# A change to a kernel

A Trainium2 kernel in Tile. Each change is traced through the code before it is run; then its result is given, and at the end why.

## The inputs

From the reference program:

~~~python
D_MODEL = 2048
BATCH = 1
SEQ = 256
DEPTH = 2
N_MIXERS = 2
N_CONV_LAYERS = (DEPTH + N_MIXERS - 1) // N_MIXERS
N_ATTN_LAYERS = DEPTH // N_MIXERS
CONV_WIDTH = 31
DIFF_HEADS = 8
DIFF_HEAD_DIM = D_MODEL // (2 * DIFF_HEADS)
DIFF_V_DIM = 2 * DIFF_HEAD_DIM
D_FF = 4 * D_MODEL
ROPE_THETA = 10000.0
Q_BLOCK = 128
DEEPNORM_ALPHA = (2.0 * DEPTH) ** 0.25
DEEPNORM_BETA = (8.0 * DEPTH) ** -0.25
LN_EPS = 1e-5
RMS_EPS = 1e-5
LAMBDA_PARAM_STD = 0.1
MAX_POS_OFFSET = 1024
kernel_name = "hybrid_conformer_conv_diff_attn_deepnorm_adaln"
~~~

The reference program's inputs, by name, type and shape:

~~~text
x: float32 [1, 256, 2048]
c: float32 [1, 2048]
positions: int32 [1, 256]
ada_w: float32 [2, 2048, 12288]
ada_b: float32 [2, 12288]
ln_mix_g: float32 [2, 2048]
ln_mix_b: float32 [2, 2048]
ln_ffn_g: float32 [2, 2048]
ln_ffn_b: float32 [2, 2048]
conv_pw1_w: float32 [1, 2048, 4096]
conv_pw1_b: float32 [1, 4096]
conv_dw_w: float32 [1, 31, 2048]
conv_dw_b: float32 [1, 2048]
conv_ln_g: float32 [1, 2048]
conv_ln_b: float32 [1, 2048]
conv_pw2_w: float32 [1, 2048, 2048]
conv_pw2_b: float32 [1, 2048]
attn_qkv_w: float32 [1, 2048, 6144]
attn_lq1: float32 [1, 128]
attn_lk1: float32 [1, 128]
attn_lq2: float32 [1, 128]
attn_lk2: float32 [1, 128]
attn_subln_g: float32 [1, 256]
attn_o_w: float32 [1, 2048, 2048]
mlp_w1: float32 [2, 2048, 8192]
mlp_b1: float32 [2, 8192]
mlp_w2: float32 [2, 8192, 2048]
mlp_b2: float32 [2, 2048]
~~~

## The kernel

This version passes the check below. Parts that the changes do not touch are left out, as marked.

~~~python
import math
from contextlib import ExitStack
import numpy as np
import concourse.bass as bass
import concourse.tile as tile
from concourse import mybir
from concourse._compat import with_exitstack
from concourse.masks import make_identity
F32 = mybir.dt.float32
F32R = mybir.dt.float32r
I32 = mybir.dt.int32
AF = mybir.ActivationFunctionType
# ... lines 13 to 15 left out
P = 128
D = 2048
S = 256
NT = S // P
KC = D // P
DFF = 4 * D
NG = 512
CW = 31
PAD = CW - 1
HD = 128
DEPTH = 2
# ... lines 27 to 33 stand in the diff
EXTRA = ({}, {}, {}, {14: "D"}, {13: "D", 15: "D"},
         {0: "P", 2: "D", 4: "P", 6: "D", 8: "P", 10: "P", 12: "D", 14: "P"})
ADA_CONV = "DPDDPDDPDDPD"
FILL = (1, 1, 2, 2)
ADA_MLP = 66
ADA_WO = 8
ADA_T2 = 16
# ... lines 41 to 47 stand in the diff
M1 = (3,17)
LATE_AT = 7
GF_USE = (2,0,1,1)
ACT_B = (0, 2)
ACT_Q = (0,2)
# ... lines 53 to 58 left out
N_RAW = 4
N_SP = 4
# ... lines 61 to 75 left out
def trunk(
    ctx: ExitStack,
    tc: tile.TileContext,
    x, c, positions, ada_w, ada_b, ln_mix_g, ln_mix_b, ln_ffn_g, ln_ffn_b,
    conv_pw1_w, conv_pw1_b, conv_dw_w, conv_dw_b, conv_ln_g, conv_ln_b,
    conv_pw2_w, conv_pw2_b, attn_qkv_w, attn_lq1, attn_lk1, attn_lq2, attn_lk2,
    attn_subln_g, attn_o_w, mlp_w1, mlp_b1, mlp_w2, mlp_b2, inv_freq, out,
):
    nc = tc.nc
    const = ctx.enter_context(tc.tile_pool(name="const", bufs=1))
    big = ctx.enter_context(tc.tile_pool(name="big", bufs=1))
    wraw = ctx.enter_context(tc.tile_pool(name="wraw", bufs=N_RAW))
    wsp = ctx.enter_context(tc.tile_pool(name="wsp", bufs=N_SP))
    work = ctx.enter_context(tc.tile_pool(name="work", bufs=2))
# ... lines 90 to 92 left out
    araw = early.enter_context(tc.tile_pool(name="araw", bufs=2))
    econv = early.enter_context(tc.tile_pool(name="econv", bufs=1))
    late = {}
    ps_mm = ctx.enter_context(tc.tile_pool(name="ps_mm", bufs=4, space=PSUM))
    ps_tp = [early.enter_context(tc.tile_pool(name="ps_tp", bufs=3, space=PSUM))]
    ps_ada = early.enter_context(tc.tile_pool(name="ps_ada", bufs=1, space=PSUM))
    def tp_tile(name):
        return ps_tp[0].tile([P, 512], F32, tag="tp", name=name)
    def mm_bank(name):
        return ps_mm.tile([P, NG], F32, tag="mm", name=name)
# ... lines 103 to 108 left out
    def inv_sqrt(dst, src, n):
        nc.gpsimd.tensor_tensor(dst, src, neg_half.broadcast_to([P, n]), op=ALU.pow)
    def load_rows(rows_list, name, queue=None):
        rt = work.tile([P, P], F32, tag="S", name=f"rows_{name}", bufs=3)
        o = 0
        for r in rows_list:
            (queue or nc.scalar).dma_start(rt[o:o + r.shape[0], :], r)
# ... lines 116 to 149 left out
    def tick(n=1):
        ticks[0] += n
        due = [f for d, f in put_off if d <= ticks[0]]
        put_off[:] = [(d, f) for d, f in put_off if d > ticks[0]]
        for f in due:
            f()
        flush()
    def flush():
        while trailing:
            trailing.pop(0)()
# ... lines 160 to 163 left out
    def ada_raw(name):
        homes = {"first": ("own", "own", ux[:, :2048], ux[:, 2048:], conv_x[:, :2048]), "own": ("own",),
                 "conv": ("own", "weights"), "pw2": ("own", ux[:, 2048:], "own", conv_x[:, :2048])}[n_raw[1]]
        home = homes[n_raw[0] % len(homes)]
# ... lines 168 to 175 left out
    def slice_tiles(i, v, f0, nf):
        n0, w = (v * KC + f0) * P, nf * P
        per = 2048 // w
# ... lines 179 to 185 left out
    def ada_slice_dve_steps(i, v, f0, nf, m, first=True):
        st = {}
        load, per, w = slice_tiles(i, v, f0, nf)
# ... lines 189 to 221 left out
    def ada_slice_steps(i, v, f0, nf, m, first=False, apart=False):
        st = {}
        load, per, w = slice_tiles(i, v, f0, nf)
# ... lines 225 to 235 left out
        def step(a):
# ... lines 237 to 239 left out
            if a == 0:
                st["ps"] = ps_ada.tile([P, NG], F32, tag="ada", name=f"aps_{i}_{v}_{f0}")[:, :w]
            for kc in range(a * per, (a + 1) * per):
                r = 32 * (kc % 4)
                nc.tensor.matmul(st["ps"][r:r + 32, :], lhsT=condr[:, kc, :], rhs=wv[:, kc % per, :],
                                 start=(kc < 4), stop=(kc >= KC - 4))
# ... lines 246 to 256 left out
    def ada_both_steps(i, f0, nf, ms):
# ... lines 258 to 261 left out
        per = 2048 // wt
        av = ada_w[i].rearrange("(kc p) n -> p kc n", p=P)
        def load(b, k=None):
            t = ada_raw(f"aw_{i}_b{k}_{f0}_{b}")
            tv = t.rearrange("p (j n) -> p j n", n=wt)
            for n, (v, _) in enumerate(ms):
                if k in (None, n):
                    n0 = (v * KC + f0) * P
# ... lines 270 to 282 left out
                st["ps"] = [t[:, :wt]] if join else [t, tp_tile(f"apsb_{i}_{f0}")]
# ... lines 284 to 312 left out
    def ada_steps(i, v, q0=0, m=None):
        st = {}
        c0, nr = q0 * NG, 32 * (4 - q0)
        def step(kc):
            w = wraw.tile([P, 2048], F32, tag="raw", name=f"adaw_{i}_{v}_{kc}")[:, c0:]
# ... lines 318 to 324 left out
            if kc == KC - 1:
                st["m"] = m or mod_tile(i, v)
                def sums():
                    ps = tp_tile(f"adps_{i}_{v}")
# ... lines 329 to 346 left out
    ada_q, items, n_items, limit = [], [], [0, 0], [5]
# ... lines 348 to 367 left out
    def load_ahead():
        while n_items[1] < len(items) and n_items[1] - n_items[0] < limit[0]:
            mode, load, _ = items[n_items[1]]
            if n_raw[1] != mode:
                n_raw[:] = [0, mode]
            load()
            n_items[1] += 1
# ... lines 375 to 377 left out
    def ada_next(n=1):
        for _ in range(n):
            if n_items[0] < n_items[1]:
                items[n_items[0]][2]()
                used(1)
# ... lines 383 to 387 left out
    def pump_ada(n):
        for _ in range(n):
            if ada_q:
                ada_q.pop(0)()
    def need(*ivs):
        assert all(iv in mods for iv in ivs), ivs
    def hT_pair(tag, name):
        hi = big.tile([P, KC, S], F32R, tag=tag + "h", name=name + "_hi")
        lo = big.tile([P, KC, S], F32R, tag=tag + "l", name=name + "_lo")
        return hi, lo
    def put_split(pair, c0, n, s0, ns, src, eng=None, trail=False):
        hi, lo = pair
        h = hi[:, c0:c0 + n, s0:s0 + ns]
        l = lo[:, c0:c0 + n, s0:s0 + ns]
        nc.scalar.copy(h, src)
        def low():
            (eng or nc.vector).tensor_tensor(l, src, h.bitcast(F32), op=ALU.subtract)
        if trail:
            trailing.append(low)
        else:
            low()
    def to_featT(src, pair, mul, add, name, c2s):
        pts = {}
        for c2 in c2s:
            pts[c2] = tp_tile(f"{name}_t{c2}")
            for j in range(2):
                cc = 2 * c2 + j
                for t in range(NT):
                    nc.tensor.transpose(out=pts[c2][:, j * S + t * P: j * S + (t + 1) * P],
                                        in_=src[:, t, cc * P:(cc + 1) * P], identity=ident)
        def rest():
            for c2, pt in pts.items():
                h32 = work.tile([P, 2, S], F32, tag="B", name=f"{name}_h{c2}")
# ... lines 421 to 428 left out
                put_split(pair, 2 * c2, 2, 0, S, h32)
        return rest
    def feat_t(src, pair, mul, add, t, name):
        def block(b):
            pt = tp_tile(f"{name}_t{t}{b}")
            h32 = work.tile([P, 4, P], F32, tag="B", name=f"{name}_h{t}{b}")
            for j in range(4):
                cc = 4 * b + j
                nc.tensor.transpose(out=pt[:, j * P:(j + 1) * P], in_=src[:, t, cc * P:(cc + 1) * P],
# ... lines 438 to 446 left out
            flush()
            put_split(pair, 4 * b, 4, t * P, P, h32, eng=nc.gpsimd if b in POOL_LO else None, trail=True)
        return [lambda b=b: block(b) for b in range(4)] + [flush]
    raws = {}
    def load_raw(src, name):
        raw = wraw.tile([P, 2048], F32, tag="raw", name=f"w_{name}")
# ... lines 453 to 461 stand in the diff
        return [rw[:, q] for q in range(2)]
    def split_raw(rq, name):
        hi = wsp.tile([P, 1024], F32R, tag="whi", name=f"wh_{name}")
# ... lines 465 to 474 stand in the diff
    def mm_parts(pss, pair, parts, kc0, first, last):
        hi, lo = pair
        for a, (wh, wl) in enumerate(parts):
            kc = kc0 + a
            for t in range(NT):
                xh = hi[:, kc, t * P:(t + 1) * P]
                xl = lo[:, kc, t * P:(t + 1) * P]
                nc.tensor.matmul(pss[t], lhsT=xh, rhs=wh, start=(kc == first), stop=False)
                nc.tensor.matmul(pss[t], lhsT=xh, rhs=wl, start=False, stop=False)
                nc.tensor.matmul(pss[t], lhsT=xl, rhs=wh, start=False, stop=(kc == last))
    jobs, halves, split = [], [], []
    def add_group(key, pair, srcs, lead=False, tail=False, pump=None, start=None, pre_t=None, on_t=None,
                  only=None, prep=None, between=None, on_pool=(), bias=None):
        blocks = [[i] for i in range(len(srcs))]
        if lead:
            blocks[:2] = [[0, 1]]
        if tail:
            blocks[-2:] = [[len(srcs) - 2, len(srcs) - 1]]
        per = srcs[0].shape[1]
        for blk in blocks:
# ... lines 495 to 519 stand in the diff
            split.append([(hv[:, a, :], lv[:, a, :]) for a in range(per)])
            if q == 1 and pump is not None:
                pump()
    def run_jobs():
        banks, h = {}, 0
        for n, job in enumerate(jobs):
            if job["start"] is not None:
                job.pop("start")()
                job["start"] = None
            pair = job["pair"]()
            key, nk = job["key"], job["nk"]
            if job["kc0"] == 0:
                banks[key] = [mm_bank(f"{key}_ps{t}") for t in range(NT)]
            pss = banks[key]
            def half(j, t):
                steps = []
                kc0 = job["kc0"] + j * len(split[h])
                for a, (wh, wl) in enumerate(split[h + j]):
                    kc = kc0 + a
                    for tt in t:
                        if job["pre_t"] is not None and kc == 0 and (tt or not job["pre_done"]):
                            for f in job["pre_t"](tt):
                                f()
                        xh = pair[0][:, kc, tt * P:(tt + 1) * P]
                        xl = pair[1][:, kc, tt * P:(tt + 1) * P]
                        if kc == 0 and job["bias"] is not None:
                            for n, (sel, row) in enumerate(job["bias"]()):
                                nc.tensor.matmul(pss[tt], lhsT=sel, rhs=row, start=(n == 0), stop=False)
                        nc.tensor.matmul(pss[tt], lhsT=xh, rhs=wh, start=(kc == 0 and job["bias"] is None),
                                         stop=False)
                        nc.tensor.matmul(pss[tt], lhsT=xh, rhs=wl, start=False, stop=False)
                        nc.tensor.matmul(pss[tt], lhsT=xl, rhs=wh, start=False, stop=(kc == nk - 1))
                        if kc == nk - 1 and job["on_t"] is not None:
                            steps.append(lambda tt=tt: job["on_t"](tt, pss[tt]))
                return steps
            if job["n"] == 2:
                for j in range(2):
                    fetch(h + j + AHEAD)
                    for f in half(j, range(NT)):
# ... lines 559 to 580 stand in the diff
                            tail, feat = [], []
                            if nxt is not None and nxt["pre_t"] is not None:
# ... lines 583 to 600 stand in the diff
        a = 2048 // width
        return [v[:, k0 + i:k0 + i + a, n0:n0 + width] for i in range(0, nk, a)]
    def ln_finish(stats, scale, name):
        mv = small.tile([P, 2], F32, tag="mv", name=f"{name}_mv")
        nc.vector.bn_aggr(mv, stats)
# ... lines 606 to 616 left out
    def normalise(src, t, mv, rs, nb, js=range(4), on_act=False):
        for j in js:
            sl = slice(j * NG, (j + 1) * NG)
            if on_act:
                nc.scalar.activation(src[:, t, sl], src[:, t, sl], AF.Identity, scale=rs, bias=nb)
            else:
                nc.vector.tensor_scalar(src[:, t, sl], src[:, t, sl], mv[:, 0:1], rs, ALU.subtract, ALU.mult)
    def gate_bcast(m, name):
        if late:
            gb = late["pool"].tile([P, D], F32, tag="gb", name=name)
# ... lines 627 to 630 left out
        rows = work.tile([P, P], F32, tag="S", name=f"{name}_r", bufs=3)[:KC, :]
# ... lines 632 to 636 left out
    def bc_row(row, name, bt=None):
        if bt is None:
            bt = work.tile([P, NG], F32, tag="bc_b2", name=name, bufs=1)
# ... lines 640 to 642 left out
    def base_x(g_row, b_row, name, first, step):
        def quarter(q):
            sl = slice(q * NG, (q + 1) * NG)
            gbr = work.tile([P, 2, NG], F32, tag="bc_gb", name=f"{name}_gb{q}", bufs=1)
            gr = bc_row(g_row[sl], f"{name}_g{q}", gbr[:, 0, :])
            if b_row is not None:
                br = bc_row(b_row[sl], f"{name}_b{q}", gbr[:, 1, :])
                nc.gpsimd.tensor_scalar(br, br, ALPHA, 0.0, ALU.mult, ALU.add)
            for t in range(NT):
                nc.gpsimd.tensor_tensor(z[:, t, sl], z[:, t, sl], gr, op=ALU.mult)
                if b_row is not None:
                    nc.gpsimd.tensor_tensor(z[:, t, sl], z[:, t, sl], br, op=ALU.add)
        for q in range(4):
            defer(first + step * q, lambda q=q: quarter(q))
    def base_bias(m, b2, b, name, step):
# ... lines 658 to 662 left out
        rows = work.tile([P, P], F32, tag="S", name=f"{name}_r", bufs=3)[:KC, :]
# ... lines 664 to 694 left out
    XW = 2 * UW - 3
# ... lines 696 to 699 left out
    pw1v = conv_pw1_w[0].rearrange("(kc p) (h n) -> p kc h n", p=P, h=2)
    cs = [{} for _ in range(8)]
    def conv_shift(j, bs=range(4)):
        u = cs[j]["u"].rearrange("p n s -> p (n s)")
        for b in bs:
            for r in range(4):
                dst, src = xs_buf[j % 2][32 * r:32 * r + 32, b, :XW], u[32 * b:32 * b + 32, r:r + XW]
# ... lines 707 to 720 left out
        cs[j]["ps", n] = ps = tp_tile(f"cv_{j}_{n}")
# ... lines 722 to 737 left out
    def conv_stats(j, n):
        ch = 2 * j + n
        for t in range(NT):
            nc.vector.bn_stats(vst[t][:, ch, :], vtok[:, t, ch * P:(ch + 1) * P])
    def glu(j):
# ... lines 743 to 745 left out
        pa = mm_bank(f"pa_{j}")
        pg = mm_bank(f"pg_{j}")
        for cc in range(2):
            for t in range(NT):
# ... lines 750 to 755 left out
        for cc in range(2):
            ch = 2 * j + cc
            sg = work.tile([P, S], F32, tag="S", name=f"sg_{j}_{cc}", bufs=3)
# ... lines 759 to 762 left out
    hT = hT_pair("hT", "h0")
    mul = small.tile([P, KC], F32, tag="hmul", name="h0_mul")
    m_sc, m_sh = mod_tile(0, SC_M), mod_tile(0, SH_M)
    acc_sb = [work.tile([P, NT, NG], F32, tag="bc_gb", name="sums_0", bufs=1)]
    acc_sb += [vtok[:, :, q * NG:(q + 1) * NG] for q in range(4)]
    acc_sb += [work.tile([P, NT, NG], F32, tag="X", name=f"sums_{g}", bufs=3) for g in range(5, NGRP)]
    for g in range(NGRP):
        cs[g]["ut"] = [acc_sb[g][:, t, :] for t in range(NT)]
# ... lines 771 to 776 left out
    def tap_columns():
# ... lines 778 to 784 left out
        for b in range(4):
            for r in range(4):
                n4 = (CW - r + 3) // 4
                dst = wcv[32 * r:32 * r + 32, :, :n4, :, b]
                src = ptv[32 * b:32 * b + 32, :, r::4, :]
                if b:
                    nc.scalar.copy(dst, src)
                else:
                    nc.vector.tensor_copy(dst, src)
        nc.vector.tensor_reduce(eye, ident.rearrange("p (r c) -> p c r", c=32), axis=AX.X, op=ALU.add)
    def other_vectors(n):
        if n == 0:
            adab.append(as_cols(small_rows["adab1"], "adab1"))
        elif n == 1:
            cv.update(lnc=as_cols(small_rows["ln"], "ln"))
        elif n == 2:
            cv.update(b1c=as_cols(small_rows["b1"], "b1"))
        else:
            cv.update(subg=as_cols(small_rows["subg"], "subg"))
            nc.vector.tensor_scalar(cv["subg"], cv["subg"], 1.0 - LAMBDA_INIT, None, ALU.mult)
    engines = mybir.EngineType
    early_pe = tc.manual_schedule(engines={engines.PE})
# ... lines 807 to 813 stand in the diff
            sc, sh = both[:1], both[1:]
            ada_step.append([([], f) for f in both[2]])
            ada_end.append((both[3],))
        else:
            sc = ada_slice_dve_steps(0, SC_M, f0, nf, m_sc)
            sh = ada_slice_steps(0, SH_M, f0, nf, m_sh, True)
            ada_step.append([(sc[1][a], sh[1][a]) for a in range(len(sc[0]))])
            ada_end.append((sc[2], sh[2]))
        pair = [[("first", sc[0][a], None), ("first", sh[0][a], None)] for a in range(len(sc[0]))]
# ... lines 823 to 853 stand in the diff
        fns = later[:]
        later.clear()
        for f in fns:
            f()
    def ada_pair(s):
        rows, sh_step = ada_step[s].pop(0)
        n = len(rows) // 2
        for f in rows[:n]:
            f()
        sh_step()
        def rest():
# ... lines 865 to 870 stand in the diff
        for t in range(NT):
            nc.scalar.activation(z[:, t, sl], z[:, t, sl], AF.Copy, scale=ALPHA)
    def end_ada(s):
        for f in ada_end[s]:
            f()
    def put_h1(s):
        c0 = SLICES[s][0]
        nc.vector.tensor_scalar(mul[:, c0:c0 + 1], m_sc[:, c0:c0 + 1], 1.0, None, ALU.add)
        pt = tp_tile(f"h0_t1_{c0}")
        for t in range(NT):
            nc.tensor.transpose(out=pt[:, t * P:(t + 1) * P], in_=z[:, t, c0 * P:(c0 + 1) * P], identity=ident)
        h32 = work.tile([P, 1, S], F32, tag="B", name=f"h0_h1_{c0}")
        nc.vector.tensor_scalar(h32[:, 0, :], pt[:, :S], mul[:, c0:c0 + 1], m_sh[:, c0:c0 + 1], ALU.mult, ALU.add)
        put_split(hT, c0, 1, 0, S, h32)
    def put_h(s, c2):
        f0, nf = SLICES[s]
        if nf == 1:
            return put_h1(s)
        if 2 * c2 == f0:
            nc.vector.tensor_scalar(mul[:, f0:f0 + nf], m_sc[:, f0:f0 + nf], 1.0, None, ALU.add)
        to_featT(z, hT, mul, m_sh, "h0", [c2])()
        if c2 % 2:
            later.append(lambda: alpha_x(c2 // 2))
    def add_up(g, s, pss):
        for t in range(NT):
            if s == 0 and t == 0:
                nc.scalar.copy(cs[g]["ut"][t], pss[t])
            elif s == 0:
                nc.vector.tensor_copy(cs[g]["ut"][t], pss[t])
# ... lines 900 to 916 stand in the diff
        pending()
    end_ada(0)
    put_h(0, 0)
    for _ in range(2):
        split_half()
    gate0 = {}
    bias0 = {}
    def pw2_bias():
        rows = work.tile([P, NG], F32, tag="bc_b2", name="pw2b", bufs=1)[0:4]
        with tc.issue_after(raws["dma"].ins):
            nc.sync.dma_start(rows, conv_pw2_b[0].rearrange("(q n) -> q n", n=NG))
        hl = work.tile([P, 2, NG], F32R, tag="X", name="pw2b_hl", bufs=3)[0:4]
        nc.scalar.copy(hl[:, 0, :], rows)
        nc.vector.tensor_tensor(hl[:, 1, :], rows, hl[:, 0, :].bitcast(F32), op=ALU.subtract)
# ... lines 931 to 934 left out
    def at(n, fn, *args):
        plan.setdefault(n, []).append(lambda: fn(*args))
    for j, c in enumerate(STAGE):
        for e in range(2):
            at(c[e] + 1, conv_out, j, e)
    for j, c in enumerate(STAGE):
        for e in range(2):
            at(c[e] + 2, conv_tok, j, e)
    for j, c in enumerate(STAGE):
        at((4, 6)[j] if j < 2 else STAGE[j - 2][0], glu, j)
    at(23, lambda: nc.scalar.activation(warm, ones[:, 0:1], AF.Silu))
    for j, c in enumerate(STAGE):
        for e in range(2):
            at(c[e], conv_products, j, e)
    for j, c in enumerate(STAGE):
        for b in range(4):
            at((5, 6, 7, 8)[b] if j == 0 else (9, 10, 11, 12)[b] if j == 1 else STAGE[j - 1][b // 2], conv_shift, j, [b])
    for j, c in enumerate(STAGE):
# ... lines 953 to 959 left out
    def run_plan(n):
        for f in plan.pop(n, []):
            f()
    for s, (f0, nf) in enumerate(SLICES):
        last = f0 + nf == KC
        h = 0
# ... lines 966 to 1002 stand in the diff
                put_h(s + 1, SLICES[s + 1][0] // 2 + n)
        if s == CV_AT:
            conv_vectors()
            tap_columns()
# ... lines 1007 to 1009 left out
        if s == OV_AT + 1:
            load_small(3, "ln", [ln_mix_g[0], ln_mix_b[0], ln_ffn_g[0], ln_ffn_b[0], ln_mix_g[1], ln_mix_b[1],
                                 mlp_b2[0], mlp_b2[1]])
            load_small(0, "subg", [attn_subln_g[0]])
    pending()
    for n in range(len(ADA_CONV)):
        run_plan(16 + n)
        ada_next()
        tick()
    first_part.__exit__(None, None, None)
    def fill(n):
        for _ in range(n):
            ada_next()
            tick()
    run_plan(28)
    fill(FILL[0])
    run_plan(29)
    run_plan(30)
    fill(FILL[1])
    assert not plan
    mv = small.tile([P, NT, 2], F32, tag="cmv", name="cln_mv", bufs=1)
    rs = small.tile([P, NT], F32, tag="crs", name="cln_rs", bufs=1)
    nb = small.tile([P, NT], F32, tag="cnb", name="cln_nb", bufs=1)
    for t in range(NT):
        nc.vector.bn_aggr(mv[:, t, :], vst[t])
    nc.vector.tensor_scalar(rs, mv[:, :, 1], LN_EPS, None, ALU.add)
    inv_sqrt(rs, rs, NT)
    nc.vector.scalar_tensor_tensor(nb, mv[:, :, 0], -1.0, rs, ALU.mult, ALU.mult)
    for q in range(4):
        for t in range(NT):
            normalise(vtok, t, mv[:, t, :], rs[:, t:t + 1], nb[:, t:t + 1], [q], on_act=(t == 1 and q != 3))
    fill(FILL[2])
    tick(10)
    need((0, G_M))
    gate0["gb"] = gate_bcast(mods[(0, G_M)], "gb0")
    oT = hT_pair("hT", "swish")
    def swish(c2):
        pt = tp_tile(f"sw_{c2}")
        y = work.tile([P, 2, S], F32, tag="B", name=f"swy_{c2}")
        for j in range(2):
            cc = 2 * c2 + j
            for t in range(NT):
# ... lines 1052 to 1073 left out
    def out_proj(pair, w2d, gate, name, pump, at_end, start=None, hold=False, on_pool=((),) * 4, bias=None):
        st = stats_tile(name)
        def on_t(q):
            def fn(t, ps):
                add_gated(ps, gate["gb"], t, q, f"{name}_g{q}{t}")
# ... lines 1079 to 1082 left out
        def add(q, **kw):
            add_group(f"{name}_{q}", pair, wtiles(w2d, 0, KC, q * NG), tail=(q == 3), pump=pump,
                      start=start if q == 0 else None, on_t=on_t(q), on_pool=on_pool[q],
                      bias=bias and bias(q), **kw)
        for q in range(4):
            if not hold:
                add(q)
            elif q < 2:
# ... lines 1091 to 1097 left out
    def pump_t2():
        n_t2[0] += 1
        if n_t2[0] == 1:
            n_t2.append(len(items) - n_items[0])
        while len(items) - n_items[0] > max(0, n_t2[1] * (1 - n_t2[0] / ADA_T2)):
            ada_next()
# ... lines 1104 to 1106 left out
    def ada_between(n):
        for _ in range(n):
            if gf_use:
                gf_use.pop(0)()
                if len(gf_use) > 1:
                    gf_load[4 - len(gf_use) + 1]()
    early_ve = tc.manual_schedule(engines={mybir.EngineType.DVE})
    out_proj(lambda: oT, conv_pw2_w[0], gate0, "pw2", pump_t2, lambda st, t: ln_t(st, t, ALPHA, "lnm0"),
             start=early_ve.__enter__, on_pool=POOL_T2,
             bias=lambda q: lambda: [(bias0["one"][:, q:q + 1].broadcast_to([4, P]), bias0["hl"][:, n, :])
                                     for n in range(2)])
    def mlp(i, ln_g, ln_b, gcol, bcol, pump, at_end, start=None, mid=None):
        gate, sc, cur = {}, {}, {}
        st = stats_tile(f"mlp{i}")
        def begin():
# ... lines 1122 to 1128 stand in the diff
        def pre_t(t):
            return feat_t(z, cur["hT"], sc["mul"], sc["add"], t, f"hm{i}")
        def start_gate():
            need((i, G_F))
            gate["gb"] = gate_bcast(mods[(i, G_F)], f"gbm{i}")
            base_bias(mods[(i, G_F)], cv["lnc"][:, 96 + KC * i:96 + KC * (i + 1)], bcol, f"basem{i}", 4)
        def begin_q(q):
            if q == 0:
                begin()
            if q == 2 and mid is not None:
                mid()
            cur["uT"] = hT_pair("uT", f"u{i}_{q}")
# ... lines 1141 to 1143 left out
        for q in range(4):
            for g in range(4):
                n0 = q * D + g * NG
                def on_t1(t, ps, q=q, g=g, n0=n0):
                    us = work.tile([P, NG], F32, tag="A", name=f"us_{i}_{q}_{g}_{t}")
                    nc.scalar.copy(us, ps)
                    uT = cur["uT"]
                    def rest():
# ... lines 1152 to 1155 left out
                        r = work.tile([P, 4, P], F32, tag="B", name=f"r_{i}_{q}_{g}_{t}")
                        f0 = i * 64 + n0 // P
# ... lines 1158 to 1165 left out
                        else:
                            nc.vector.tensor_tensor(r, pt.rearrange("p (a n) -> p a n", a=4),
                                                    cv["b1c"][:, f0:f0 + 4].unsqueeze(2).broadcast_to([P, 4, P]),
                                                    op=ALU.add)
                            nc.vector.scalar_tensor_tensor(r, r, 0.0, r, ALU.max, ALU.mult)
# ... lines 1171 to 1179 stand in the diff
                    add_gated(ps, gate["gb"], t, n, f"w2g_{i}_{q}_{n}_{t}")
                    if q == 3:
                        nc.vector.bn_stats(st[t][:, n, :], z[:, t, n * NG:(n + 1) * NG])
                        if n == 3:
                            return at_end(st, t)
                add_group(f"w2_{i}_{q}_{n}", lambda: cur["uT"], wtiles(mlp_w2[i], q * KC, KC, n * NG), pump=pump,
                          start=(lambda q=q: begin_w2(q)) if n == 0 else None,
                          tail=(q == 3 and n == 3), on_t=on_t2)
    def begin_late():
        ada_next(100)
        while not all(iv in mods for iv in [(0, SC_F), (0, SH_F)]):
            tick()
        defer(LATE_AT, close_early)
    def close_early():
# ... lines 1194 to 1196 left out
        late["pool"] = ctx.enter_context(tc.tile_pool(name="late", bufs=1))
    n_ada0 = 7 * KC
    tiles_done = [0]
    def pump_slow():
# ... lines 1201 to 1208 left out
        while late and ada_q and n_ada0 - len(ada_q) < int(want + 1e-6):
            pump_ada(1)
    mlp(0, ln_mix_g[0], ln_mix_b[0], cv["lnc"][:, 0:16], cv["lnc"][:, 16:32], pump_slow,
        lambda st, t: ln_t(st, t, ALPHA, "lna"), start=begin_late, mid=lambda: attn_tables())
    at = {}
    def attn_tables():
        posi = small.tile([P, NT], I32, tag="posi", name="posi", bufs=1)
        with tc.issue_after(raws["dma"].ins):
            nc.sync.dma_start(posi, positions[0].rearrange("(t p) -> p t", p=P))
        posf = small.tile([P, NT], F32, tag="posf", name="posf", bufs=1)
# ... lines 1219 to 1221 left out
        rope = const.tile([P, 3, NT, 64], F32, tag="early1", name="rope")
        at.update(cos=rope[:, 0], sinP=rope[:, 1], sinN=rope[:, 2])
        def positions_f():
            nc.vector.tensor_copy(posf, posi)
        def angles(t, which, dst):
            ang = work.tile([P, 64], F32, tag="S", name=f"ang{t}{which}", bufs=3)
            nc.vector.tensor_scalar(ang, ivf, posf[:, t:t + 1], None, ALU.mult)
            kk = work.tile([P, 64], F32, tag="S", name=f"kk{t}_{which}", bufs=3)
            nc.vector.tensor_scalar(kk, ang, 1.0 / TWO_PI, which, ALU.mult, ALU.add)
            nc.vector.tensor_scalar(kk, kk, MAGIC, None, ALU.add)
            nc.vector.tensor_scalar(kk, kk, MAGIC, None, ALU.subtract)
            rr = work.tile([P, 64], F32, tag="S", name=f"rr{t}_{which}", bufs=3)
# ... lines 1234 to 1240 left out
        def negative():
            for t in range(NT):
                nc.vector.tensor_scalar(at["sinN"][:, t, :], at["sinP"][:, t, :], -1.0, None, ALU.mult)
        lrow = work.tile([P, 4, HD], F32, tag="bc_gb", name="lrow", bufs=1)[0:1]
        for n, v in enumerate((attn_lq1, attn_lk1, attn_lq2, attn_lk2)):
# ... lines 1246 to 1251 left out
        def lam_sums():
            lpr = work.tile([P, 2, HD], F32, tag="S", name="lpr", bufs=3)[0:1]
            nc.vector.tensor_tensor(lpr, lrow[:, 0::2, :], lrow[:, 1::2, :], op=ALU.mult)
            nc.vector.tensor_reduce(lsum, lpr, axis=AX.X, op=ALU.add)
            nc.scalar.activation(lexp, lsum, AF.Exp)
        def lam_one():
            nc.vector.tensor_tensor(lam1, lexp[:, 0:1], lexp[:, 1:2], op=ALU.subtract)
# ... lines 1259 to 1268 left out
        for t in range(NT):
            steps += [lambda t=t: angles(t, 0.0, at["sinP"]), lambda t=t: angles(t, 0.25, at["cos"])]
        steps += [negative, lam_sums, lam_one, lam_all]
        for n, f in enumerate(steps):
            defer(4 + 3 * n, f)
    sc1 = {}
# ... lines 1275 to 1281 stand in the diff
                                           ALPHA, "ha")
    def pre_attn(t):
        return feat_t(z, sc1["hT"], sc1["mul"], sc1["add"], t, "ha")
    gate1 = {}
    def start_gate1():
# ... lines 1287 to 1289 left out
    def rope_evac(nm, g, kv):
        def on_t(t, ps):
            ph = ps.rearrange("p (h d) -> p h d", h=4)
            p1 = work.tile([P, 4, P], F32, tag="A", name=f"rp1_{nm}{g}{t}")
            nc.vector.tensor_tensor(p1.rearrange("p h (b d) -> p (h b) d", b=2),
                                    ps.rearrange("p (h d) -> p h d", d=64),
                                    at["cos"][:, t, :].unsqueeze(1).broadcast_to([P, 8, 64]), op=ALU.mult)
            p2 = work.tile([P, 4, P], F32, tag="B", name=f"rp2_{nm}{g}{t}")
# ... lines 1298 to 1302 left out
            def rest():
# ... lines 1304 to 1306 left out
                if t == 0:
                    kv[nm] = work.tile([P, 4, S], F32, tag="X", name=f"{nm}T_{g}", bufs=3)
                nc.scalar.copy(kv[nm][:, :, t * P:(t + 1) * P], pt.rearrange("p (h n) -> p h n", h=4))
            defer(3, rest)
        return on_t
    def unit(g, hh, qb, kv):
# ... lines 1313 to 1315 left out
        def s1():
# ... lines 1317 to 1323 left out
            sm = work.tile([P, 2, S], F32, tag="C", name=f"{nm}_sm")
# ... lines 1325 to 1328 left out
            nc.vector.tensor_reduce(mx, sm[:, :, :kend], axis=AX.X, op=ALU.max)
# ... lines 1330 to 1335 left out
        def s1b():
# ... lines 1337 to 1340 left out
            nc.vector.scalar_tensor_tensor(sm[:, 0, :kend], sm[:, 0, :kend], rz[:, 0:1],
                                           sm[:, 1, :kend], ALU.mult, ALU.subtract)
        def s2():
# ... lines 1344 to 1348 left out
            aT = work.tile([P, S], F32, tag="R", name=f"{nm}_aT", bufs=3)
            nc.scalar.copy(aT[:, :kend], ap_[:, :kend])
            d["aT"] = aT
        def s3():
# ... lines 1353 to 1358 left out
            on = work.tile([P, 256], F32, tag="S", name=f"{nm}_on", bufs=3)
# ... lines 1360 to 1365 left out
        def s4():
            on = d["on"]
            po = tp_tile(f"{nm}_ot")
            o32 = work.tile([P, 2, P], F32, tag="bc_gb", name=f"{nm}_o32", bufs=1)
# ... lines 1370 to 1374 left out
                                        None, ALU.mult)
            put_split(sc1["oT"], (2 * g + hh) * 2, 2, qb * P, P, o32, trail=True)
        return s1, s1b, s2, s3, s4
    plan = {False: ((4, 8, 12, 16), (5, 9, 13, 17), (7, 11, 15, 19), (10, 14, 18, 22), (13, 17, 21, 25)),
            True: ((4, 6, 9, 12), (5, 7, 10, 13), (6, 9, 12, 14), (8, 11, 14, 16), (10, 13, 16, 18))}
# ... lines 1380 to 1387 stand in the diff
        def start_units(g=g, kv=kv):
            units = [unit(g, hh, qb, kv) for hh in range(2) for qb in range(NT)]
            for u, stages in enumerate(units):
                for stage, at_ticks in zip(stages, plan[g == 3]):
                    defer(at_ticks[u], stage)
        def keep_v(t, ps, g=g, kv=kv):
            if t == 0:
                kv["v"] = work.tile([P, NT, NG], F32, tag="X", name=f"vs_{g}", bufs=3)
            nc.scalar.copy(kv["v"][:, t, :], ps)
        add_group(f"qkv_v{g}", pair, wtiles(attn_qkv_w[0], 0, KC, 2 * D + g * NG), pump=pump_slow,
                  start=start_units, on_t=keep_v)
    out_proj(lambda: sc1["oT"], attn_o_w[0], gate1, "wo", pump_slow, lambda st, t: ln_t(st, t, ALPHA, "lnm1"),
             start=lambda: defer(2, start_gate1), hold=True)
    fin = {}
    def last_ln(st, t):
        if t == 0:
            fin["gb"] = big.tile([P, 2, D], F32, tag="hTh", name="fin")
            nc.sync.dma_start(fin["gb"][:, 0, :], ln_ffn_g[1].partition_broadcast(P))
            nc.sync.dma_start(fin["gb"][:, 1, :], ln_ffn_b[1].partition_broadcast(P))
# ... lines 1407 to 1409 left out
        def norm(t, qs, on_ve):
# ... lines 1411 to 1413 left out
            for q in qs:
                sl = slice(q * NG, (q + 1) * NG)
                if on_ve:
                    nc.vector.scalar_tensor_tensor(z[:, t, sl], z[:, t, sl], mv[:, 0:1], gbt[:, 0, sl],
                                                   ALU.subtract, ALU.mult)
# ... lines 1419 to 1427 left out
    mlp(1, ln_mix_g[1], ln_mix_b[1], cv["lnc"][:, 64:80], cv["lnc"][:, 80:96], pump_slow, last_ln)
    run_jobs()
    tick(20)
    early_ve.__exit__(None, None, None)
    early_pe.__exit__(None, None, None)
_INS = ['x', 'c', 'positions', 'ada_w', 'ada_b', 'ln_mix_g', 'ln_mix_b', 'ln_ffn_g', 'ln_ffn_b',
        'conv_pw1_w', 'conv_pw1_b', 'conv_dw_w', 'conv_dw_b', 'conv_ln_g', 'conv_ln_b',
        'conv_pw2_w', 'conv_pw2_b', 'attn_qkv_w', 'attn_lq1', 'attn_lk1', 'attn_lq2', 'attn_lk2',
        'attn_subln_g', 'attn_o_w', 'mlp_w1', 'mlp_b1', 'mlp_w2', 'mlp_b2']
def kernel(**inputs):
# ... lines 1438 to 1441 left out
    inputs = dict(inputs)
    inputs["inv_freq"] = (np.float32(10000.0) ** (
        -np.arange(0, HD, 2, dtype=np.float32) / np.float32(HD))).astype(np.float32)
    for name in _INS + ["inv_freq"]:
        a = np.ascontiguousarray(inputs[name])
        arrays[f"in_{name}_dram"] = a
        args.append(nc.dram_tensor(f"in_{name}_dram", a.shape, mybir.dt.from_np(a.dtype),
                                   kind="ExternalInput").ap())
    args.append(nc.dram_tensor("out_dram", (1, S, D), F32, kind="ExternalOutput").ap())
# ... lines 1451 to 1454 left out
~~~

## The check

Each version is built for the chip and then run in the instruction-level simulator with its race detector on. The run must end, and the outputs must be finite and agree with the reference within bounds. A version can fail by a data race, a semaphore race, a deadlock, NaN or inf, wrong values, a read of memory that it has not written, or a refusal by the build. The simulator fills memory that was never written with NaN and refuses most reads of bytes that still belong to an earlier tile. Tile gives a tile its slot at its first write; tiles of one tag take their slots in the order in which the code first writes them, while other ready work may be reordered; a deadlock over slots is found when the kernel is built.

## Change 1, to the kernel above

~~~diff
--- before.py
+++ after.py
@@ -27,7 +27,7 @@
 NGRP = 8
 SLICES = ((0, 1), (1, 1), (2, 2), (4, 4), (8, 4), (12, 4))
 BOTH_PE = 4
-PAIR_AT = ((4,), (2, 5), (1, 3, 5, 6), (1, 4, 7, 10), (1, 4, 7, 10), ())
+PAIR_AT = ((4,), (2, 5), (2, 4, 5, 7), (1, 4, 7, 10), (1, 4, 7, 10), ())
 END_AT = (5, 6, 7, 12, 12, None)
 X_AT = {(0, 0): (256, 512), (1, 0): (512, 1024), (3, 0): (1024, 2048)}
 STAGE = ((9, 11), (13, 15), (16, 17), (18, 19), (20, 21), (22, 23), (24, 25), (26, 27))
@@ -41,7 +41,7 @@
 AHEAD = 4
 POOL_LO = (3,)
 U_WAIT = 2
-POOL_LEAD = (1,2,3)
+POOL_LEAD = ()
 POOL_TAIL = (-1,-3)
 GF_LOAD = 16
 M2 = (196, 207)
@@ -453,9 +453,7 @@
         rv = raw.rearrange("p (a h n) -> p a h n", a=src.shape[1], h=2)
         for h in range(2):
             raws["dma"] = nc.sync.dma_start(rv[:, :, h, :], src[:, :, h, :])
-        if src.shape[1] == 4:
-            rw = raw.rearrange("p (q a n) -> p q a n", q=2, a=2)
-        elif src.shape[1] == 2:
+        if src.shape[1] == 2:
             rw = raw.rearrange("p (a h q n) -> p q a h n", a=2, h=2, q=2)
         else:
             rw = raw.rearrange("p (h q b n) -> p q b h n", h=2, q=2, b=2)
@@ -465,10 +463,7 @@
         lo = wsp.tile([P, 1024], F32R, tag="wlo", name=f"wl_{name}")
         hv = hi.rearrange("p (a n) -> p a n", n=NG)
         lv = lo.rearrange("p (a n) -> p a n", n=NG)
-        if len(rq.shape) == 4:
-            hq, lq = [v.rearrange("p a (h n) -> p a h n", h=2) for v in (hv, lv)]
-        else:
-            hq, lq = hv, lv
+        hq, lq = [v.rearrange("p a (h n) -> p a h n", h=2) for v in (hv, lv)]
         nc.scalar.copy(hq, rq)
         nc.vector.tensor_tensor(lq, rq, hq.bitcast(F32), op=ALU.subtract)
         return [(hv[:, a, :], lv[:, a, :]) for a in range(2)]
@@ -495,25 +490,37 @@
             if only is not None and blk[0] not in only:
                 continue
             first = blk[0] == 0
-            jobs.append(dict(key=key, pair=pair, n=2 * len(blk), kc0=blk[0] * per, nk=per * len(srcs),
+            jobs.append(dict(key=key, pair=pair, n=2 * len(blk), own=int(lead) if first else 0, kc0=blk[0] * per, nk=per * len(srcs),
                              start=start if first else None, pre_t=pre_t if first else None, pre_done=False, prep=prep if first else None, on_t=on_t, bias=bias if first else None,
                              between=between if first else None))
             for i in blk:
                 for q in range(2):
                     pool = ((lead and 2 * i + q in POOL_LEAD) or (tail and 2 * (i - len(srcs)) + q in POOL_TAIL)
                             or 2 * i + q in on_pool)
-                    halves.append((f"{key}_{i}", srcs[i], q, pump, nc.gpsimd if pool else nc.vector))
-    def fetch(n):
+                    home = (None, "x", "late")[2 * i + q + 1] if lead and 2 * i + q < lead else None
+                    halves.append((f"{key}_{i}", srcs[i], q, pump, nc.gpsimd if pool else nc.vector, home))
+    def fetch(n, low=None):
         while len(split) < min(n, len(halves)):
-            name, src, q, pump, eng = halves[len(split)]
+            name, src, q, pump, eng, home = halves[len(split)]
             if q == 0:
                 raws["raw"] = wraw.tile([P, 2048], F32, tag="raw", name=f"w_{name}")
                 raws["dma"] = nc.sync.dma_start(raws["raw"].rearrange("p (a n) -> p a n", a=src.shape[1]), src)
             rq = raws["raw"][:, q * 1024:(q + 1) * 1024]
-            hi = wsp.tile([P, 1024], F32R, tag="whi", name=f"wh_{name}_{q}")
-            lo = wsp.tile([P, 1024], F32R, tag="wlo", name=f"wl_{name}_{q}")
+            if home == "x":
+                hi = work.tile([P, 1024], F32R, tag="X", name=f"wh_{name}_{q}", bufs=3)
+                lo = work.tile([P, 1024], F32R, tag="X", name=f"wl_{name}_{q}", bufs=3)
+            elif home == "late":
+                hi = late["pool"].tile([P, 1024], F32R, tag="whi", name=f"wh_{name}_{q}")
+                lo = late["pool"].tile([P, 1024], F32R, tag="wlo", name=f"wl_{name}_{q}")
+            else:
+                hi = wsp.tile([P, 1024], F32R, tag="whi", name=f"wh_{name}_{q}")
+                lo = wsp.tile([P, 1024], F32R, tag="wlo", name=f"wl_{name}_{q}")
             nc.scalar.copy(hi, rq)
-            eng.tensor_tensor(lo, rq, hi.bitcast(F32), op=ALU.subtract)
+            if low is None:
+                eng.tensor_tensor(lo, rq, hi.bitcast(F32), op=ALU.subtract)
+            else:
+                low.append(lambda lo=lo, rq=rq, hi=hi, eng=eng: eng.tensor_tensor(
+                    lo, rq, hi.bitcast(F32), op=ALU.subtract))
             per = src.shape[1] // 2
             hv = hi.rearrange("p (a n) -> p a n", a=per)
             lv = lo.rearrange("p (a n) -> p a n", a=per)
@@ -559,22 +566,35 @@
                         f()
                     tick()
             else:
+                nxt = jobs[n + 1] if n + 1 < len(jobs) else None
+                own, more = job["own"], nxt["own"] if nxt is not None else 0
+                if more:
+                    change = tc.manual_schedule(engines={mybir.EngineType.Activation})
+                    change.__enter__()
                 fetch(h + 4)
                 tail = []
+                if more and nxt["prep"] is not None and nxt["prep"][0]:
+                    nxt.pop("prep")[1]()
+                    nxt["prep"] = None
                 for t in range(NT):
                     if job["between"]:
                         job["between"](GF_USE[2 * t])
                     for j in range(4):
                         if job["between"] and j == 2:
                             job["between"](GF_USE[2 * t + 1])
-                        if t == NT - 1:
-                            fetch(h + j + AHEAD)
+                        if t == NT - 1 and not more and not own:
+                            fetch(h + 4 + j)
+                        if t == NT - 1 and more and j >= 2:
+                            fetch(h + 4 + min(more + j - 1, 3))
                         steps = half(j, [t])
+                        if t == 0 and more and 1 <= j <= more:
+                            fetch(h + 4 + j)
+                        if t == NT - 1 and own:
+                            fetch(h + 4 + max(j + 1, own))
                         if steps and t == 0:
                             tail = steps[0]() or []
-                            nxt = jobs[n + 1] if n + 1 < len(jobs) else None
                             if nxt is not None and nxt["prep"] is not None:
-                                tail.append(nxt["prep"])
+                                tail.append(nxt["prep"][1])
                         elif steps:
                             for f in tail:
                                 f()
@@ -583,18 +603,25 @@
                                 nxt["start"]()
                                 nxt["start"], nxt["pre_done"] = None, True
                                 feat = nxt["pre_t"](0)
+                            low = []
                             if feat:
                                 feat.pop(0)()
+                                fetch(h + 4 + 4, low)
                             tail = steps[0]() or []
                             while tail or feat:
                                 if tail:
                                     tail.pop(0)()
+                                flush()
                                 if feat:
                                     feat.pop(0)()
+                                if low and not tail:
+                                    low.pop(0)()
                         elif t == NT - 1 and tail:
                             tail.pop(0)()
                         if j % 2:
                             tick()
+                if own:
+                    change.__exit__(None, None, None)
             h += job["n"]
     def wtiles(w2d, k0, nk, n0, width=NG):
         v = w2d.rearrange("(kc p) n -> p kc n", p=P)
@@ -807,7 +834,7 @@
     early_pe.__enter__()
     first_part = tc.manual_schedule(engines={engines.DVE, engines.Activation, engines.SP})
     first_part.__enter__()
-    ada_step, ada_end = [], []
+    ada_step, ada_end, item_end = [], [], []
     for s, (f0, nf) in enumerate(SLICES):
         if s < BOTH_PE:
             both = ada_both_steps(0, f0, nf, ((SC_M, m_sc), (SH_M, m_sh)))
@@ -823,31 +850,43 @@
         for h in range(-1, 16):
             if s == 0 and h < 0:
                 items.extend(i for p in pair for i in p)
+                pair = []
             elif s and h in PAIR_AT[s - 1]:
                 items.extend(pair.pop(0))
             if s and h in EXTRA[s - 1]:
                 add_items("first", EXTRA[s - 1][h])
+            if not pair and len(item_end) == s:
+                item_end.append(len(items))
     extra = [EXTRA[-1][h] for h in sorted(EXTRA[-1])]
     add_items("own", extra)
     add_items("conv", ADA_CONV)
     add_items("pw2", "P" * sum(FILL) + "DDDDP" * 8)
     assert not any(later_ada.values())
-    w_src = [(f"pw1_{g}_{s}", pw1v[:, f0:f0 + nf, :, g * 256:(g + 4 // nf) * 256])
-             for s, (f0, nf) in enumerate(SLICES) for g in range(0, NGRP, 4 // nf)]
-    w_raw, w_parts, n_w = [], [], [0, 0]
+    w_src = []
+    for s, (f0, nf) in enumerate(SLICES):
+        ng, nk = (4, 1) if nf == 1 else (2, 2)
+        w_src += [(f"pw1_{g}_{s}_{k}", pw1v[:, f0 + k:f0 + k + nk, :, g * 256:(g + ng) * 256], s)
+                  for g in range(0, NGRP, ng) for k in range(0, nf, nk)]
+    w_raw, w_parts, n_w, w_free = [], [], [0, 0], [N_RAW]
     def load_w():
-        if n_w[0] < len(w_src):
-            name, src = w_src[n_w[0]]
-            w_raw.append((load_raw(src, name), name))
+        while w_free[0] and n_w[0] < len(w_src):
+            name, src, s = w_src[n_w[0]]
+            if s < BOTH_PE and n_items[1] < item_end[s]:
+                break
+            w_raw.append((load_raw(src, name), name, max(1, SLICES[s][1] // 2)))
             n_w[0] += 1
+            w_free[0] -= 1
     def split_half():
         if w_raw:
-            raw, name = w_raw[0]
-            q = n_w[1]
+            per, nr = n_w[1], w_raw[0][2]
+            raw, name, _ = w_raw[per % nr]
+            q = per // nr
             w_parts.append(split_raw(raw[q], f"{name}_{q}"))
-            n_w[1] = 1 - q
+            n_w[1] = (per + 1) % (2 * nr)
             if q:
-                w_raw.pop(0)
+                w_free[0] += 1
+                if n_w[1] == 0:
+                    del w_raw[:nr]
                 load_w()
     later = []
     def pending():
@@ -865,6 +904,7 @@
             for f in rows[n:]:
                 f()
             used(2)
+            load_w()
         later.append(rest)
     def alpha_x(q):
         sl = slice(q * NG, (q + 1) * NG)
@@ -900,17 +940,11 @@
             else:
                 nc.vector.tensor_tensor(cs[g]["ut"][t], cs[g]["ut"][t], pss[t], op=ALU.add)
     xv = x[0].rearrange("(t p) d -> p t d", p=P)
-    limit[0] = 2
-    load_ahead()
-    nc.sync.dma_start(z[:, :, 0:256], xv[:, :, 0:256])
-    load_w()
-    load_w()
-    limit[0] = 4
-    load_ahead()
-    load_w()
-    load_w()
-    limit[0] = 5
-    load_ahead()
+    for limit[0] in (2, 4, 5):
+        load_ahead()
+        if limit[0] == 2:
+            nc.sync.dma_start(z[:, :, 0:256], xv[:, :, 0:256])
+        load_w()
     adab.append(as_cols(adab0_rows, "adab0"))
     while ada_step[0]:
         ada_pair(0)
@@ -966,37 +1000,46 @@
         if s == 1:
             load_small(0, "conv", [conv_pw1_b[0], conv_dw_b[0], conv_ln_g[0], conv_ln_b[0]])
             nc.sync.dma_start(taps, conv_dw_w[0].rearrange("k (q c) -> (k q) c", q=4))
-        for g in range(NGRP):
-            pss = [mm_bank(f"pw1_{g}_{s}_ps{t}") for t in range(NT)]
-            for q in range(max(1, nf // 2)):
-                if (s, h) in X_AT:
-                    a, b = X_AT[s, h]
-                    nc.sync.dma_start(z[:, :, a:b], xv[:, :, a:b])
-                if nf > 1 or g % 2 == 0:
-                    split_half()
-                    parts = w_parts.pop(0)
-                mm_parts(pss, hT, parts if nf > 1 else parts[g % 2:g % 2 + 1], f0 + 2 * q, f0, f0 + nf - 1)
-                pending()
-                if h in PAIR_AT[s]:
-                    ada_pair(s + 1)
-                if not last and h >= END_AT[s]:
-                    n = h - END_AT[s] - 1
-                    if n < 0:
-                        pending()
-                        end_ada(s + 1)
-                    elif n < (SLICES[s + 1][1] + 1) // 2:
-                        put_h(s + 1, SLICES[s + 1][0] // 2 + n)
-                if last:
-                    run_plan(h)
-                    tick()
-                    if h == 9:
-                        limit[0] = 4
-                if h in EXTRA[s]:
-                    ada_next()
-                if s == len(SLICES) - 2 and h == 11:
-                    limit[0] = 2
-                h += 1
-            later.append(lambda g=g, s=s, pss=pss: add_up(g, s, pss))
+        if nf == 1:
+            units = [(g, 0) for g in range(NGRP)]
+        else:
+            units = [(g, k) for g in range(NGRP) for k in range(0, nf, 2)]
+        pss = {}
+        for g, k in units:
+            if k == 0:
+                pss[g] = [mm_bank(f"pw1_{g}_{s}_ps{t}") for t in range(NT)]
+            if (s, h) in X_AT:
+                a, b = X_AT[s, h]
+                nc.sync.dma_start(z[:, :, a:b], xv[:, :, a:b])
+            if nf > 1:
+                split_half()
+            if nf > 1 or g % 2 == 0:
+                parts = w_parts.pop(0)
+            mm_parts(pss[g], hT, parts if nf > 1 else parts[g % 2:g % 2 + 1], f0 + k, f0, f0 + nf - 1)
+            pending()
+            if nf == 1 and g % 2:
+                split_half()
+            if h in PAIR_AT[s]:
+                ada_pair(s + 1)
+            if not last and h >= END_AT[s]:
+                n = h - END_AT[s] - 1
+                if n < 0:
+                    pending()
+                    end_ada(s + 1)
+                elif n < (SLICES[s + 1][1] + 1) // 2:
+                    put_h(s + 1, SLICES[s + 1][0] // 2 + n)
+            if last:
+                run_plan(h)
+                tick()
+                if h == 9:
+                    limit[0] = 4
+            if h in EXTRA[s]:
+                ada_next()
+            if s == len(SLICES) - 2 and h == 11:
+                limit[0] = 2
+            h += 1
+            if k + 2 >= nf:
+                later.append(lambda g=g, s=s, ps=pss[g]: add_up(g, s, ps))
         if not last:
             pending()
             for n in range(h - END_AT[s] - 1, (SLICES[s + 1][1] + 1) // 2):
@@ -1122,7 +1165,7 @@
             if start is not None:
                 start()
             cur["hT"] = hT_pair("hT", f"hm{i}")
-            base_x(ln_g, None, f"basem{i}", 6, 4)
+            base_x(ln_g, None, f"basem{i}", 18, 4)
         def prep():
             need((i, SC_F), (i, SH_F))
             sc["mul"], sc["add"] = h_scalars(gcol, bcol, mods[(i, SC_F)], mods[(i, SH_F)], ALPHA, f"hm{i}")
@@ -1171,9 +1214,9 @@
                         put_split(uT, g * 4, 4, t * P, P, r, trail=True)
                     defer(U_WAIT, rest)
                 first = q == 0 and g == 0
-                add_group(f"w1_{i}_{q}_{g}", lambda: cur["hT"], wtiles(mlp_w1[i], 0, KC, n0), pump=pump, lead=first,
+                add_group(f"w1_{i}_{q}_{g}", lambda: cur["hT"], wtiles(mlp_w1[i], 0, KC, n0), pump=pump, lead=(i + 1) * first,
                           start=(lambda q=q: begin_q(q)) if g == 0 else None,
-                          pre_t=pre_t if first else None, on_t=on_t1, prep=prep if first else None,
+                          pre_t=pre_t if first else None, on_t=on_t1, prep=(i == 1, prep) if first else None,
                           between=ada_between if first and i == 0 else None)
             for n in range(4):
                 def on_t2(t, ps, q=q, n=n):
@@ -1275,7 +1318,7 @@
     def begin_attn():
         sc1["hT"] = hT_pair("hT", "ha")
         sc1["oT"] = hT_pair("uT", "attno")
-        base_x(ln_ffn_g[0], ln_ffn_b[0], "basea", 6, 5)
+        base_x(ln_ffn_g[0], ln_ffn_b[0], "basea", 18, 5)
     def prep_attn():
         need((1, SC_M), (1, SH_M))
         sc1["mul"], sc1["add"] = h_scalars(cv["lnc"][:, 32:48], cv["lnc"][:, 48:64], mods[(1, SC_M)], mods[(1, SH_M)],
@@ -1380,8 +1423,8 @@
     for g in range(4):
         kv = {}
         pair = lambda: sc1["hT"]
-        add_group(f"qkv_q{g}", pair, wtiles(attn_qkv_w[0], 0, KC, g * NG), pump=pump_slow, lead=(g == 0),
-                  start=begin_attn if g == 0 else None, prep=prep_attn if g == 0 else None, pre_t=pre_attn if g == 0 else None,
+        add_group(f"qkv_q{g}", pair, wtiles(attn_qkv_w[0], 0, KC, g * NG), pump=pump_slow, lead=2 * (g == 0),
+                  start=begin_attn if g == 0 else None, prep=(True, prep_attn) if g == 0 else None, pre_t=pre_attn if g == 0 else None,
                   on_t=rope_evac("q", g, kv))
         add_group(f"qkv_k{g}", pair, wtiles(attn_qkv_w[0], 0, KC, D + g * NG), pump=pump_slow,
                   on_t=rope_evac("k", g, kv))
~~~

### Trace

1. Hunks in order.
   - `PAIR_AT[2]` becomes (2,4,5,7) and `POOL_LEAD` becomes ().
   - `load_raw` and `split_raw` lose their four-chunk form (wraw tag "raw", wsp tags "whi"/"wlo").
   - `add_group` gains `own` and `home`. `fetch` can put a half into work tag "X" or into the late pool (new tags "whi"/"wlo"), and can postpone the low part.
   - `run_jobs` refetches around a tail/lead pair under an Activation manual schedule, and runs `prep` earlier.
   - `w_src`, `load_w` and `split_half` work on two-chunk tiles, with `w_free` and an `item_end` gate.
   - The startup loop and the pw1 loop are rewritten.
   - `base_x` first ticks go from 6 to 18; `lead` becomes a count; `prep` becomes a tuple.

2. Shapes. For nf=1 the source is [P,1,2,1024], for nf=2 and nf=4 it is [P,2,2,512]; all hold 2048 elements. With a=2, `"p (a h q n) -> p q a h n"` gives `rq` as [P,2,2,256] with q choosing the even or odd g. With a=1, b plays that part. Both are four-dimensional, so the single remaining `hq, lq` view fits 1024 elements.

3. Can `split_half` pair the wrong chunks at nf=4? nr=2. per=0 takes tile 0 q=0 (g, k=0), per=1 tile 1 q=0 (g, k=2), per=2 tile 0 q=1 (g+1, k=0), per=3 tile 1 q=1. `units` runs (g,0),(g,2),(g+1,0),(g+1,2): the same order. Tile 0 is counted free after per=2, when both its halves have been issued, and `del w_raw[:nr]` follows per=3.

4. Can the gate starve `w_raw`, so that `w_parts.pop(0)` meets an empty list? Taking nf pairs per gated slice, as the `PAIR_AT` entry counts imply, `item_end` is 2, 4, 8, 16. The body of `used` is left out; it is taken to advance and load ahead.
   - Startup: limit 2 loads two items and the two s=0 tiles. Limit 4 admits the two s=1 tiles; `w_free`=0. After `ada_pair(0)`, `n_items`=(2,7).
   - s=0: a tile frees before the loop and another at g=3, and the gate holds at 7<8. The pair of h=4 runs its rest at g=5, giving (4,9), and two s=2 tiles load.
   - s=1: rests at h=3 and h=6 give (6,11) and (8,13). The last s=2 tiles load; s=3 is held at 13<16.
   - s=2: the rest at h=3 gives 15, still held. At h=5 `split_half` takes the last s=2 half and `w_raw` is empty. `pending()` in that same trip runs the h=4 rest, giving 17, and four s=3 tiles load. At h=6 `split_half` finds one.
   The list holds at least one part at every pop, so no trip is starved.

5. Is every modulation ready in slice 2? Pairs fall at 2, 4, 5 and 7. At h=7 `ada_pair(3)` precedes `pending()` and `end_ada(3)`. All four are issued.

6. wraw slots. At most four tiles are out, and each new load is issued after both splits of the tile it replaces. SP, ACT and DVE run in written order there, so each wait points backwards. In s=5 the conv-mode load that may use "weights" comes at h=10, where 13 of 16 halves are split and two tiles are live; two slots are free.

7. wsp slots across tail and lead. The tail holds four halves.
   - more=1: at t=0, j=1 lead half 0 goes to X. At t=1, j=2 and j=3 fetch halves 1 and 2 into the slots of tail halves 0 and 1, whose last matmuls are already written. Half 3 follows after `half(3,[1])`.
   - more=2: halves 0 and 1 go to X and late at j=1 and j=2; half 2 at t=1, j=2; half 3 last.
   - In the lead job, own=1 gives fetches h+5, h+6, h+7, h+8 after each t=1 half. own=2 gives h+6, none, h+7, h+8. Each finds a free slot or one whose half has just been issued.

8. Can the postponed low be skipped, leaving `lo` unwritten? `low` gets one entry. `feat` has five functions, four left after the first pop, so the `while tail or feat` loop runs. `low.pop(0)()` fires once `tail` is empty, in the last trip at the latest. The write precedes the lead's matmuls.

9. X has three 4 KiB slots. Before mlp 0, `pw2b_hl` holds one and hi/lo take the other two, formerly sums_6 and sums_7. Before qkv, X is otherwise idle. Before mlp 1, the g=3 units end 18 ticks after v3 begins, well before the tail of wo. The late pool exists from mlp 0 onward, and half 1 uses it only for qkv and mlp 1. It grows by 8 KiB a partition; its total cannot be formed because allocations are left out.

10. Does the later `base_x` reorder updates of z? Let `begin` run at tick B. One tick follows in the tail job, four in the lead, four in the rest of the group, then 24, so w2 starts at B+33. The mlp quarters run at B+18, 22, 26 and 30, ahead of `add_gated`. The body of `begin_w2` is left out; if it starts the gate, the bias additions also come later. Both `feat_t` reads of z lie before B+18.

11. `bc_gb` has one slot. Could a `base_x` quarter in attention be written between o32 and its trailing low? v0 starts at B+17, so s4 falls at B+30, 34, 38, 42, and `base_x` at B+18, 23, 28, 33. No tick is shared, and `tick` flushes trailing work at its end.

12. The early `prep` runs `need` at the start of the tail job instead of inside it. Its assertion depends on how far `pump_slow` has got; those lines are left out. `tail.append(nxt["prep"][1])` is guarded by None after the pop. `change` is entered in the tail and left in the following lead.

13. hi and lo remain SBUF tiles written by ScalarE and by VectorE or GpSimd and read by TensorE, all legal. The Trainium skill notes that engines synchronise only through semaphores; these are tracked tiles, so their new homes carry that ordering.

14. Weighing: the riskiest new access is the matmul read of the postponed `lo`, closed by `if low and not tail: low.pop(0)()`. Remaining exposure is the late pool's size and the early `need`, both behind hidden lines. The forecast is a pass.

Verdict before the run: it passes the check (chance of passing: 77 in 100).

### Result

The version passed the check.

## Why change 1 passed

A near version deadlocked:

~~~text
DeadlockException: Deadlock detected!
Tile aw_0_2_8_3_1824 (needed by I-1825, InstDMACopy from kernel.py::183) is waiting for a slot of tag 'araw' of pool 'araw' (bufs=2); all of that tag's slots are held by aw_0_2_0_4_1687, aw_0_2_8_2_1757.
Tile pa_1_1800 (needed by I-1802, InstMatmult from kernel.py::778) is waiting for a slot of tag 'mm' of pool 'ps_mm' (bufs=4); all of that tag's slots are held by pw1_2_5_ps0_1715, pw1_2_5_ps1_1716, pw1_3_5_ps0_1759, pw1_3_5_ps1_1760.
If the tiles on a line above must be live at the same time, raise bufs= for their tag or give some of them another tag.
  line 1492, in kernel: with tile.TileContext(nc, schedule_with_timeline_sim=True) as tc:
~~~

From that version to this one:

~~~diff
--- before.py
+++ after.py
@@ -874,16 +874,18 @@
             if s < BOTH_PE and n_items[1] < item_end[s]:
                 break
-            w_raw.append((load_raw(src, name), name))
+            w_raw.append((load_raw(src, name), name, max(1, SLICES[s][1] // 2)))
             n_w[0] += 1
             w_free[0] -= 1
     def split_half():
         if w_raw:
-            raw, name = w_raw[0]
-            q = n_w[1]
+            per, nr = n_w[1], w_raw[0][2]
+            raw, name, _ = w_raw[per % nr]
+            q = per // nr
             w_parts.append(split_raw(raw[q], f"{name}_{q}"))
-            n_w[1] = 1 - q
+            n_w[1] = (per + 1) % (2 * nr)
             if q:
-                w_raw.pop(0)
                 w_free[0] += 1
+                if n_w[1] == 0:
+                    del w_raw[:nr]
                 load_w()
     later = []
@@ -1002,5 +1004,5 @@
             units = [(g, 0) for g in range(NGRP)]
         else:
-            units = [(g + i, k) for g in range(0, NGRP, 2) for k in range(0, nf, 2) for i in range(2)]
+            units = [(g, k) for g in range(NGRP) for k in range(0, nf, 2)]
         pss = {}
         for g, k in units:
~~~

The tight place is `ps_mm` in slice 5: `bufs=4`, two banks for each open pw1 group, two more for each `glu` (`pa`, `pg`). The passing order `(g, k) for g in range(NGRP) for k in range(0, nf, 2)` opens one group at a time. `glu(1)` runs at h=6, trip (3,0). `pending()` in that trip has already written `add_up` for group 2, and `pa_0`/`pg_0` were read at h=4. Only group 3 holds banks, so two are free. At h=9 and 13 one group is open again.

The near version's `(g + i, k) ... for i in range(2)` visits (2,0), (3,0), (2,2), (3,2) at h=4 to 7. At h=6 groups 2 and 3 hold all four banks, exactly the holders the message lists against `pa_1`. Group 3's last matmuls come at h=7 behind `pa_1`'s on PE, which `early_pe` keeps in written order. Group 2's `add_up` is written in h=7's `pending()`, after `glu(1)`, while DVE and Activation are also held to written order. Hence a cycle. The `araw` wait is likely a consequence.

The deciding rule, a tile needs a free slot of its tag at its first write, comes from the task's statement of the check and the message. Build-time only, so nothing reached a chip; the passing run settles nothing about one.

The trace in hindsight. The forecast was right. One detail of step 4 is off: at g=7 of s=0 the first s=1 tile is freed and a third s=2 tile already loads, so only one s=2 tile is left to load in s=1; the gate argument stands. No step decided the real risk, however: step 3 wrote out the passing unit order, but only to match splits with units, and no step counted `ps_mm` banks when `glu` asks for two more. Step 14 named the postponed `lo` as riskiest instead. The pass settles the doubts left open in steps 9 and 12: the late pool's 8 KiB fitted and the earlier `need` held. Steps 4 (`used`), 9 (allocations), 10 (`begin_w2`) and 12 (`pump_slow`) rested on left-out lines; step 8 did not, since its loop ends with `tail` empty whatever its length.

To carry over. When a loop over accumulation groups is reordered under a manual schedule, count the PSUM slots held at every trip where interleaved work asks for banks of the same tag, and check that each release that the request needs is written before it.
